# A change to a kernel

A Trainium2 kernel in Tile. Each change is traced through the code before it is run; then its result is given, and at the end why.

## The inputs

From the reference program:

~~~python
D_MODEL = 1024
BATCH = 1
SEQ = 256
DEPTH = 2
GRID_W = 64
CTX_LEN = 256
ROPE_BASE = 10000.0
N_MOD = 6
MLA_HEADS = 8
MLA_Q_RANK = 256
MLA_KV_RANK = 128
MLA_NOPE = 64
MLA_ROPE = 32
MLA_V = 64
MLA_SCALE = (MLA_NOPE + MLA_ROPE) ** -0.5
Q_BLOCK = 128
RET_HEADS = 8
RET_DK = 64
RET_DV = 64
RET_CHUNK = 128
DN_HEADS = 8
DN_DK = 128
DN_DV = 128
DN_CONV = 5
DN_CHUNK = 64
PEER_HEADS = 8
PEER_KEYS = 128
PEER_N = PEER_KEYS * PEER_KEYS
PEER_QDIM = 256
PEER_TOPK = 16
PEER_BLOCK = 128
DEEPNORM_ALPHA = (2 * DEPTH) ** 0.25
DEEPNORM_BETA = (8 * DEPTH) ** -0.25
N_EVEN = (DEPTH + 1) // 2
N_ODD = DEPTH // 2
AR_SIZES = (MLA_Q_RANK, MLA_KV_RANK, MLA_ROPE, RET_HEADS * RET_DK, RET_HEADS * RET_DK, RET_HEADS * RET_DV, RET_HEADS * RET_DV)
AR_IN = MLA_Q_RANK + MLA_KV_RANK + MLA_ROPE + 2 * RET_HEADS * RET_DK + 2 * RET_HEADS * RET_DV
AR_OUT = MLA_HEADS * MLA_V + RET_HEADS * RET_DV
DN_IN = 2 * DN_HEADS * DN_DK + 2 * DN_HEADS * DN_DV + 4 * DN_HEADS
~~~

The reference program's inputs, by name, type and shape:

~~~text
x: float32 [1, 256, 1024]
c: float32 [1, 1024]
ctx: float32 [1, 256, 1024]
c_ctx: float32 [1024]
ada_w: float32 [2, 1024, 6144]
ada_b: float32 [2, 6144]
ln1_g: float32 [2, 1024]
ln1_b: float32 [2, 1024]
ln2_g: float32 [2, 1024]
ln2_b: float32 [2, 1024]
ar_w_in: float32 [1, 1024, 2464]
mla_q_norm: float32 [1, 256]
mla_w_uq: float32 [1, 256, 768]
mla_kv_norm: float32 [1, 128]
mla_w_ukv: float32 [1, 128, 1024]
ret_gn_g: float32 [1, 512]
ar_w_out: float32 [1, 1024, 1024]
dn_w_in: float32 [1, 1024, 4128]
dn_conv: float32 [1, 5, 3072]
dn_a_log: float32 [1, 2, 8]
dn_dt_bias: float32 [1, 2, 8]
dn_norm_g: float32 [1, 128]
dn_w_out: float32 [1, 1024, 1024]
peer_w_q: float32 [2, 1024, 2048]
peer_k1: float32 [2, 8, 128, 128]
peer_k2: float32 [2, 8, 128, 128]
peer_u: float32 [2, 16384, 1024]
peer_v: float32 [2, 16384, 1024]
~~~

## The kernel

This version passes the check below. Parts that the changes do not touch are left out, as marked.

~~~python
# ... lines 1 to 6 stand in the diff
from concourse import mybir
F32 = mybir.dt.float32
F32R = mybir.dt.float32r
F16 = mybir.dt.float16
I32 = mybir.dt.int32
U32 = mybir.dt.uint32
AF = mybir.ActivationFunctionType
ALU = mybir.AluOpType
AX = mybir.AxisListType
PSUM = bass.MemoryType.PSUM
DRAM = bass.MemoryType.DRAM
P = 128
D = 1024
KD = D // P
T = 256
NTB = T // P
T2 = 2 * T
ALPHA = math.sqrt(2.0)
MLA_SCALE = 96.0 ** -0.5
NH = 8
NE = 128
TOPK = 16
OH = 16
WG = 32
# ... lines 31 to 36 stand in the diff
def _consts():
    c = {}
    c["ident"] = np.eye(P, dtype=np.float32)
    def rope(dim):
        n = dim // 4
        inv = 10000.0 ** (-np.arange(n, dtype=np.float64) / n)
        row = np.repeat(np.arange(T // 64), 64).astype(np.float64)
        col = np.tile(np.arange(64), T // 64).astype(np.float64)
        ang = np.concatenate([row[:, None] * inv, col[:, None] * inv], axis=-1)
        return np.cos(ang).T, np.sin(ang).T
    cos, sin = rope(32)
    cosf = np.concatenate([cos, cos])
    sinf = np.concatenate([-sin, sin])
    qt = np.zeros((P, 2 * T))
    qt[:64] = 1.0
    qt[64:96, :T] = 1.0
    qt[64:96, T:] = cosf
    qt[96:, T:] = sinf
    c["ropeq"] = qt.astype(np.float32)
    kt = np.zeros((P, 2 * T))
    kt[64:, :T] = 1.0
    kt[0:32, T:] = kt[32:64, T:] = sinf
    kt[64:96, T:] = kt[96:, T:] = cosf
    c["ropek"] = kt.astype(np.float32)
    cos, sin = rope(64)
    c["rcos"] = np.tile(np.concatenate([cos, cos]), (2, 1)).astype(np.float32)
    c["rsin"] = np.tile(np.concatenate([-sin, sin]), (2, 1)).astype(np.float32)
    perm = np.zeros((P, P), np.float32)
    for m in range(P):
        perm[(m // 64) * 64 + (m % 64 + 32) % 64, m] = 1.0
    c["perm"] = perm
    lg = np.log1p(-np.exp2(-5.0 - np.arange(NH)))[:, None, None]
    t = np.arange(T, dtype=np.float64)
    dself = np.exp(np.abs(t[None, :] - t[:, None])[None] * lg) * 0.125
    dctx = (np.exp((T + t[None, :] - t[:, None])[None] * lg) + np.exp((T - t[None, :] + t[:, None])[None] * lg)) * 0.125
    def lay(d):
        return np.ascontiguousarray(d.reshape(NH, NTB, P, T).transpose(0, 2, 1, 3)).astype(np.float32)
    c["dself"], c["dctx"] = lay(dself), lay(dctx)
    blk = np.zeros((P, P), np.float32)
    blk[:64, :64] = blk[64:, 64:] = 1.0 / 64
    c["blk"] = blk
    half = np.zeros((P, 2), np.float32)
    half[:64, 0] = half[64:, 1] = 1.0
    c["half"] = half
    i = np.arange(P)
    c["gt"] = (i[:, None] > i[None, :]).astype(np.float32)
    c["le"] = (i[:, None] <= i[None, :]).astype(np.float32)
    c["lt"] = (i[:, None] < i[None, :]).astype(np.float32)
    c["ge"] = (i[:, None] >= i[None, :]).astype(np.float32)
    q = i // 32
    c["own"] = (q[:, None] == np.arange(4)[None, :]).astype(np.float32)
    c["par"] = (q[:, None] % 2 == np.arange(2)[None, :]).astype(np.float32)
    c["nxt"] = np.stack([(q[:, None] + s == np.arange(4)[None, :]) & (q[:, None] % 2 == (1 - s) // 2) for s in (1, -1)], 1).astype(np.float32)
    return c
SMALL = {"ident": [P], "gt": [P], "le": [P], "lt": [P], "ge": [P], "own": [4], "par": [2], "nxt": [2, 4], "half": [2],
         "ada_c": [2, 6, KD], "ln_c": [2, 2, 2, KD], "q_norm": [2], "kv_norm": [1], "gn_g": [4],
         "dn_conv": [24, 5], "dn_al": [16], "dn_dt": [16], "dn_ng": [1]}
def _kmaj(w):
    k, n = w.shape
    return np.ascontiguousarray(w.reshape(k // P, P, n).transpose(1, 0, 2))
def _chunks(w):
    k, n = w.shape
    return np.ascontiguousarray(w.reshape(k // P, P, n // P, P).transpose(2, 1, 0, 3))
def _bcast(v):
    return np.ascontiguousarray(np.broadcast_to(v[None, :], (P, v.shape[0])))
def _cols(v):
    return np.ascontiguousarray(v.reshape(-1, P).T)
def layout(i):
    i = {k: np.asarray(v) for k, v in i.items()}
    a = {}
    x = np.concatenate([i["ctx"][0], i["x"][0]])
    a["x"] = np.ascontiguousarray(x.reshape(4, P, D).transpose(1, 0, 2))
    a["xT"] = _kmaj(np.ascontiguousarray(x.T))
    a["cc"] = np.ascontiguousarray(np.stack([_cols(i["c_ctx"]), _cols(i["c"][0])], -1))
    a["c_row"] = np.ascontiguousarray(np.broadcast_to(np.stack([i["c_ctx"], i["c"][0]]), (P, 2, D)))
    a["ada_w"] = np.ascontiguousarray(i["ada_w"][0, :, :2 * D].reshape(KD, P, 4, 512).transpose(2, 1, 0, 3))
    a["ada_t"] = np.ascontiguousarray(i["ada_w"].transpose(0, 2, 1).reshape(2, 6, KD, P, D))
    a["ada_c"] = np.ascontiguousarray(i["ada_b"].reshape(2, 6, KD, P).transpose(3, 0, 1, 2))
    for n in ("ln1_g", "ln1_b", "ln2_g", "ln2_b"):
        a[n] = np.stack([_bcast(i[n][l]) for l in range(2)])
    a["ln_c"] = np.ascontiguousarray(np.stack([np.stack([np.stack([_cols(i[f"ln{w}_{z}"][l]) for z in "gb"], 1) for w in (1, 2)], 1) for l in range(2)], 1))
    w = i["ar_w_in"][0]
    kr = w[:, 384:416]
    sw = np.concatenate([kr[:, 16:], kr[:, :16]], 1)
    wt = np.concatenate([w[:, :384], sw, sw, kr, kr, w[:, 416:1440], w[:, 1952:2464]], 1)
    a["ar_in"] = _chunks(wt)
    a["ar_rv"] = _kmaj(w[:, 1440:1952])
    uq = i["mla_w_uq"][0].reshape(256, NH, 96)
    r = uq[:, :, 64:]
    uq = np.concatenate([uq, r[:, :, 16:], r[:, :, :16]], -1)
    a["uq"] = _kmaj(uq.reshape(256, NH * P))
    ukv = i["mla_w_ukv"][0]
    a["uk"] = np.ascontiguousarray(ukv)
    a["uv"] = np.ascontiguousarray(ukv.reshape(P, NH, P)[:, :, 64:].reshape(P, 512))
    a["q_norm"] = _cols(i["mla_q_norm"][0])
    a["kv_norm"] = _cols(i["mla_kv_norm"][0])
    a["gn_g"] = _cols(i["ret_gn_g"][0])
    a["ar_out"] = _kmaj(i["ar_w_out"][0])
    w = i["dn_w_in"][0]
    a["dn_in"] = _chunks(w[:, :4096])
    a["dn_ab"] = _kmaj(w[:, 4096:])
    a["dn_conv"] = np.ascontiguousarray(i["dn_conv"][0].reshape(5, 24, P).transpose(2, 1, 0))
    a["dn_al"] = _bcast(i["dn_a_log"][0].reshape(16))
    a["dn_dt"] = _bcast(i["dn_dt_bias"][0].reshape(16))
    a["dn_ng"] = _cols(i["dn_norm_g"][0])
    a["dn_out"] = _kmaj(i["dn_w_out"][0])
    a["p_wq"] = np.stack([_chunks(i["peer_w_q"][l]) for l in range(2)])
    k12 = np.stack([i["peer_k1"], i["peer_k2"]], 2)
    a["p_k"] = np.ascontiguousarray(k12.transpose(0, 4, 1, 2, 3).reshape(2, P, 16, P))
    a["p_u"] = np.ascontiguousarray(i["peer_u"].reshape(2, NE, P, KD, P).transpose(0, 1, 4, 3, 2))
    a["p_v"] = np.ascontiguousarray(i["peer_v"].reshape(2, NE, P, D))
    a.update(_consts())
    a["small"] = np.concatenate([a.pop(n).reshape(P, -1) for n in SMALL], 1)
    return a
def weave(*gens, until=None, steps=1):
    live = list(gens)
    while live:
        for g in list(live):
            if next(g, live) is live:
# ... lines 156 to 170 stand in the diff
    def tile(self, shape, dtype, tag=None, **kw):
        pool, tag, bufs = self.other.get(tag, (self.pool, tag, kw.pop("bufs", None)))
        return pool.tile(shape, dtype, tag=tag, **{**kw, "bufs": bufs})
class Model:
    def __init__(self, nc, tc, a, dbg=None):
        self.nc, self.tc, self.a = nc, tc, a
        self.dbg = dbg or (lambda *x: None)
        self.n = 0
    def pool(self, es, name, bufs=1, space=None, side="left"):
        kw = {} if space is None else {"space": space}
        return es.enter_context(self.tc.tile_pool(name=name, bufs=bufs, side=side, reuse_waits="tile", **kw))
    def mm(self, out, l, r, start=True, stop=True):
        self.nc.tensor.matmul(out, l, r, start=start, stop=stop)
    def mm3(self, out, ls, rs, start, stop):
        m = self.mm
        m(out, ls[0], rs[0], start, False)
        m(out, ls[0], rs[1], False, False)
        m(out, ls[1], rs[0], False, stop)
    def split(self, pool, x, shape, tag, bufs=None, eng=None, hi_eng="act"):
        nc = self.nc
        self.n += 1
        hi = pool.tile(shape, F32R, tag=tag + "h", name=f"{tag}h{self.n}", bufs=bufs)
        lo = pool.tile(shape, F32R, tag=tag + "l", name=f"{tag}l{self.n}", bufs=bufs)
        if hi_eng == "act":
            nc.scalar.activation(hi, x, AF.Copy)
        else:
            nc.vector.tensor_copy(hi, x)
        (eng or nc.vector).tensor_sub(lo, x, hi.bitcast(F32))
        return hi, lo
    def consts(self, es):
        nc = self.nc
        p = self.const = self.pool(es, "const")
        small = p.tile([P, sum(int(np.prod(s)) for s in SMALL.values())], F32, name="small")
        nc.sync.dma_start(small, self.a["small"])
        self.c, at = {}, 0
        for n, s in SMALL.items():
            v = small[:, at:at + int(np.prod(s))]
            at += int(np.prod(s))
            if len(s) > 1:
                names = [f"d{i}" for i in range(len(s))]
                v = v.rearrange(f"p ({' '.join(names)}) -> p {' '.join(names)}", **dict(zip(names, s)))
            self.c[n] = v
        ones = p.tile([P, P], F32, name="c_ones")
        nc.vector.memset(ones, 1.0)
        self.c["ones"] = ones
        it = p.tile([P, P], F16, name="c_iota")
        nc.gpsimd.iota(it, pattern=[[1, P]], base=0, channel_multiplier=0, allow_small_or_imprecise_dtypes=True)
        self.c["iota"] = it
        for nm, v in (("e5", 1e-5), ("e6", 1e-6)):
            t = p.tile([P, 1], F32, name="c_" + nm)
            nc.vector.memset(t, v)
            self.c[nm] = t
        self.mod = {}
        for l in range(2):
            for m in range(6):
                self.mod[l, m] = p.tile([P, KD, 2], F32, name=f"mod{l}{m}")
    def ada_first(self, pool, ps, xT):
        nc = self.nc
        cc = pool.tile([P, KD, 2], F32, name="cc")
        nc.sync.dma_start(cc, self.a["cc"])
        nc.scalar.activation(cc, cc, AF.Silu)
        for m in range(2):
            rows = pool.tile([2, D], F32, tag="adar", name=f"adar{m}", bufs=1)
            for h in range(2):
                g = 2 * m + h
                o = ps.tile([P, 512], F32, tag="ps", name=f"adap{g}")
                for k0 in range(0, KD, 4):
                    w = pool.tile([P, 4, 512], F32, tag="adaw", name=f"adaw{g}{k0}", bufs=3)
                    nc.sync.dma_start(w, self.a["ada_w"][g, :, k0:k0 + 4, :])
                    for k in range(4):
                        self.mm(o[:2, :], cc[:, k0 + k, :], w[:, k, :], k0 + k == 0, k0 + k == KD - 1)
                nc.scalar.copy(rows[:, h * 512:(h + 1) * 512], o[:2, :])
                nc.scalar.dma_start(xT[:, 2 * g:2 * g + 2, :], self.a["xT"][:, 2 * g:2 * g + 2, :])
            o = ps.tile([P, KD, 2], F32, tag="ps", name=f"adat{m}")
            for k in range(KD):
                self.mm(o[:, k, :], rows[:, k * P:(k + 1) * P], self.c["ident"][:2, :2])
            b = self.c["ada_c"][:, 0, m, :].unsqueeze(2).broadcast_to([P, KD, 2])
            nc.vector.scalar_tensor_tensor(self.mod[0, m], o, float(m), b, ALU.add, ALU.add)
    def silu_rows(self, pool):
        t = pool.tile([P, 2, D], F32, name="c_row")
        self.nc.gpsimd.dma_start(t, self.a["c_row"])
        self.nc.scalar.activation(t, t, AF.Silu)
        self.crow = t
    def ada_unit(self, pool, l, m, k, streams):
        nc = self.nc
        self.n += 1
        w = pool.tile([P, D], F32, tag="adat", name=f"adat{l}{m}{k}", bufs=2)
        nc.sync.dma_start(w, self.a["ada_t"][l, m, k])
        for s in streams:
            j = pool.tile([P, D], F16, tag="adaj", name=f"adaj{l}{m}{k}{s}", bufs=1)
            acc = self.mod[l, m][:, k, s:s + 1]
            nc.vector.tensor_tensor_reduce(j, w, self.crow[:, s, :], op0=ALU.mult, op1=ALU.add, scale=1.0, scalar=self.c["ada_c"][:, l, m, k:k + 1], accum_out=acc)
            if m in (1, 4):
                nc.vector.tensor_scalar_add(acc, acc, 1.0)
    def gate_row(self, pool, ps, l, m, s):
        nc = self.nc
        t = pool.tile([P, D], F32, name=f"gate{l}{m}{s}")
        for h in range(2):
            o = ps.tile([P, 512], F32, tag="ps", name=f"adag{l}{m}{s}{h}")
            for k in range(4):
                self.row_bcast(pool, o[:, k * P:(k + 1) * P], self.mod[l, m][:, h * 4 + k, s:s + 1])
            nc.scalar.copy(t[:, h * 512:(h + 1) * 512], o)
        return t
    def row_bcast(self, pool, out, col):
        self.n += 1
        g = pool.tile([P, P], F32, tag="gcol", name=f"gcol{self.n}", bufs=3)
        self.nc.vector.tensor_scalar_mul(g, self.c["ones"], col)
        self.mm(out, g, self.c["ident"])
    def rstd(self, out, x, scale, eps):
        self.nc.scalar.activation(out, x, AF.Sqrt, bias=self.c[eps][:x.shape[0], :], scale=scale)
        self.nc.vector.reciprocal(out, out)
    def rstd_steps(self, pool, out, x, scale, eps, tag):
        nc, V = self.nc, self.nc.vector
        self.n += 1
        a, y, z = (pool.tile(out.shape, F32, tag=tag + n, name=f"{tag}{n}{self.n}", bufs=2) for n in "ayz")
# ... lines 286 to 293 stand in the diff
    def norm_rows(self, pool, l, which, tag=None):
        rows = []
        for z in "gb":
            t = pool.tile([P, D], F32, name=f"l{z}{l}{which}", **({"tag": tag, "bufs": 2} if tag else {}))
            self.nc.gpsimd.dma_start(t, self.a[f"ln{which}_{z}"][l])
            rows.append(t)
        return rows
    def gates(self, pool, ps, l, which, streams):
        return {s: self.gate_row(pool, ps, l, 2 if which == 1 else 5, s) for s in streams}
    def norm(self, pool, x, ys, gate, z=None):
        nc = self.nc
        self.n += 1
        n = self.n
        t = pool.tile([P, D], F32, tag="lnz", name=f"lnz{n}", bufs=2)
        st = pool.tile([P, 2, 6], F32, tag="lnst", name=f"lnst{n}", bufs=2)
        for h in range(2):
            sl = slice(h * 512, (h + 1) * 512)
            nc.vector.tensor_mul(t[:, sl], ys[h], gate[:, sl])
            if z is None:
                nc.vector.scalar_tensor_tensor(t[:, sl], x[:, sl], ALPHA, t[:, sl], ALU.mult, ALU.add)
            else:
                nc.vector.tensor_add(t[:, sl], t[:, sl], z[:, sl])
            nc.vector.bn_stats(st[:, h, :], t[:, sl])
        mv = pool.tile([P, 2], F32, tag="lnmv", name=f"lnmv{n}", bufs=2)
        nc.vector.bn_aggr(mv, st)
        rs = pool.tile([P, 2], F32, tag="lnrs", name=f"lnrs{n}", bufs=2)
        self.rstd(rs[:, :1], mv[:, 1:2], 1.0, "e5")
        nc.vector.scalar_tensor_tensor(rs[:, 1:], mv[:, 0:1], -1.0, rs[:, :1], ALU.mult, ALU.mult)
        nc.scalar.activation(x, t, AF.Identity, bias=rs[:, 1:], scale=rs[:, :1])
    def affine(self, eng, x, rows):
        eng.tensor_mul(x, x, rows[0])
        eng.tensor_add(x, x, rows[1])
    def modulate(self, pool, ps, l, m, x, s, hs, i0, ln):
        nc = self.nc
        sl = slice(i0 * P, (i0 + 2) * P)
        g, b = (self.c["ln_c"][:, ln[0], ln[1] - 1, z, :] for z in range(2))
        sc = pool.tile([P, KD], F32, tag="msc", name=f"msc{l}{m}{s}", bufs=2)
        sh = pool.tile([P, KD], F32, tag="msh", name=f"msh{l}{m}{s}", bufs=2)
        nc.vector.tensor_mul(sc, self.mod[l, m + 1][:, :, s], g)
        nc.vector.tensor_mul(sh, self.mod[l, m + 1][:, :, s], b)
        nc.vector.tensor_add(sh, sh, self.mod[l, m][:, :, s])
        for k in range(KD):
            self.n += 1
            o = ps.tile([P, 512], F32, tag="ps", name=f"xt{self.n}")
            for i in range(2):
                nc.tensor.transpose(o[:, i * P:(i + 1) * P], x[2 * s + i][:, k * P:(k + 1) * P], self.c["ident"])
            t = pool.tile([P, T], F32, tag="hf", name=f"hf{self.n}", bufs=3)
            nc.vector.tensor_scalar(t, o[:, :T], sc[:, k:k + 1], sh[:, k:k + 1], ALU.mult, ALU.add)
            nc.scalar.copy(hs[0][:, k, sl], t)
            (nc.gpsimd if k % 2 else nc.vector).tensor_sub(hs[1][:, k, sl], t, hs[0][:, k, sl].bitcast(F32))
    def norm_modulate(self, pool, ps, ln, mod, x, streams, ys, gates, hs, zs=None):
        l, m = mod
        def norms(s, y):
            for tb in (2 * s, 2 * s + 1):
                self.norm(pool, x[tb], y[tb], gates[s], zs and zs[tb])
        y = {2 * streams[0] + i: ys(2 * streams[0] + i) for i in range(2)}
        norms(streams[0], y)
        for i, s in enumerate(streams):
# ... lines 352 to 357 left out
    def mixer0(self, open_x, open_h):
        nc, a, c = self.nc, self.a, self.c
        es, eq, eh, ew, ep = (ExitStack() for _ in range(5))
# ... lines 361 to 494 left out
        with ExitStack() as e2:
# ... lines 496 to 502 left out
            weave(low(), pipe([key()] + [ret_proj(j) for j in range(4, 16)], 2), units())
            weave(ret_v())
# ... lines 505 to 625 left out
        rest = pipe([retain(hp) for hp in range(4)], 2)
        weave(pipe([attend(h) for h in range(NH)], 3), until=rest)
        ea.close()
        with ExitStack() as e2:
            p = self.pool(e2, "m0o", 1, side="right")
            w = []
            for k in range(KD):
# ... lines 633 to 635 left out
                next(rest, None)
            weave(rest)
# ... lines 638 to 651 left out
            rows = self.gates(p, ps, 0, 1, (0, 1))
# ... lines 653 to 660 left out
    def route(self, l, hs, parts, ps, first, pd, early):
# ... lines 662 to 666 left out
        V = p.tile([P, nb, NH, 2, TOPK], F32, name=f"V{l}")
        I = p.tile([P, nb, NH, 2, TOPK], U32, name=f"I{l}")
        SC = p.tile([P, nb, NH, TOPK], F32, name=f"SC{l}")
        J = p.tile([P, nb, NH, TOPK], U32, name=f"J{l}")
# ... lines 671 to 718 left out
        def choose(part):
            pr = pipe([project(part, j) for j in range(16)], 2)
            for _ in range(2 * AHEAD):
                next(pr)
                yield
            tp = chain.from_iterable(top(part, j) for j in range(16))
            while True:
# ... lines 726 to 731 left out
        gates, iT, gT = [None] * nb, [None] * nb, [None] * nb
        def decode(part):
            tbs = parts[part]
            n = len(tbs)
            M = n * NH * TOPK
            t0, u = slice(tbs[0], tbs[0] + n), f"{l}{part}"
            g = p.tile([P, n * NH, TOPK], F32, tag="g", bufs=min(2, len(parts)), name="g" + u)
            SCv = SC[:, t0].rearrange("p b h k -> p (b h) k")
            nc.vector.tensor_sub(g, SCv, SCv[:, :, 0:1].broadcast_to([P, n * NH, TOPK]))
            nc.scalar.activation(g, g, AF.Exp)
            gs = p.tile([P, n * NH], F32, tag="gs", bufs=min(2, len(parts)), name="gs" + u)
# ... lines 743 to 745 left out
            nc.vector.tensor_mul(g, g, gs.unsqueeze(2).broadcast_to([P, n * NH, TOPK]))
# ... lines 747 to 763 left out
            If = p.tile([P, n, NH, 2, TOPK], F16, tag="If", bufs=min(2, len(parts)), name="If" + u)
            nc.vector.tensor_copy(If, I[:, t0])
            for i, tb in enumerate(tbs):
                gates[tb] = g[:, i * NH:(i + 1) * NH, :], ra[:, i * P:(i + 1) * P], rb[:, i * P:(i + 1) * P], If[:, i]
        def slots(tb):
            t = f"{l}{tb}"
            g, ra, rb, If = gates[tb]
            tr = ps.tile([P, 512], F32, tag="ps", name="tr" + t)
            for n, r in enumerate((ra, rb)):
# ... lines 773 to 776 left out
                eh = eq.rearrange("p (h k) a -> p h k a", h=NH)
                nc.vector.tensor_tensor(eh, eh, If[:, :, n, :].unsqueeze(2).broadcast_to([P, NH, TOPK, 16]), ALU.mult)
# ... lines 779 to 821 left out
        for part, tbs in enumerate(parts):
            weave(work)
# ... lines 824 to 828 left out
            for _ in range(lead):
# ... lines 830 to 832 left out
            for i, tb in enumerate(tbs):
                if i + 1 < len(tbs):
                    slots(tbs[i + 1])
                weave(spread(tb, *SHARE[part + 1 == len(parts)]), until=work)
        weave(work)
        es.close()
        return wd
    class Dense:
# ... lines 841 to 844 left out
        def early(self, es, ps):
            self.pg = self.m.pool(es, f"gelu{self.l}", 1)
            return chain.from_iterable(self.act(c, ps, "ps") for c in range(self.ring))
# ... lines 848 to 860 left out
        def run(self, wd, done, pool, psa, psv, fill, sums=None, ready=None):
# ... lines 862 to 897 left out
            for c0 in [*range(0, NE - 2 * G, G), NE - 2 * G]:
                group = []
                for c in range(c0, c0 + G if c0 < NE - 2 * G else NE):
                    if c >= done:
                        weave(self.act(c, psa, "act", False))
# ... lines 903 to 918 left out
    def deltanet(self, hs, next_h, open_x, ahead, xt, ps):
# ... lines 920 to 926 left out
        vd = self.dram.tile([4, P, NH, P], F32, name="vd")
        p = self.pool(es, "dn", 1, side=side)
        kT = p.tile([P, NH, T2], F32, name="kT")
        sm = {n: p.tile([P, 4, 16], F32, name=n) for n in ("g", "beta", "negc", "sfx", "tot")}
        ew = ExitStack()
        pv = self.pool(ew, "dnv", 2)
# ... lines 933 to 938 left out
        def gates(pw, pv):
            w = pv.tile([P, KD, 32], F32, tag="wab", name="wab", bufs=1)
            nc.sync.dma_start(w, a["dn_ab"])
            ws = self.split(pv, w, [P, KD, 32], "ab", bufs=1)
            al, dt = c["dn_al"], c["dn_dt"]
            nc.scalar.activation(al, al, AF.Exp)
            nc.vector.tensor_scalar_mul(al, al, -1.0)
            xa, xb, y, t2 = (pw.tile([P, 4, 16], F32, name="sp" + n, bufs=1) for n in "abcd")
            o = ps.tile([P, 512], F32, tag="ps", name="abp")
            for k in range(KD):
                self.mm3(o[:32, :], (ws[0][:, k, :], ws[1][:, k, :]), (hs[0][:, k, :], hs[1][:, k, :]), k == 0, k == KD - 1)
            ab = pw.tile([32, 4, P], F32, name="abT", bufs=1)
            nc.scalar.copy(ab, o[:32, :].rearrange("p (b t) -> p b t", b=4))
            yield
            o = ps.tile([P, 4, 32], F32, tag="ps", name="abt")
            for tb in range(4):
                nc.tensor.transpose(o[:, tb, :], ab[:, tb, :], c["ident"][:32, :32])
            nc.vector.tensor_add(xa, o[:, :, :16], dt.unsqueeze(1).broadcast_to([P, 4, 16]))
            nc.scalar.activation(xb, o[:, :, 16:], AF.Exp, scale=-1.0)
            nc.vector.tensor_scalar_add(xb, xb, 1.0)
            nc.vector.reciprocal(sm["beta"], xb)
            nc.vector.tensor_scalar_mul(t2, xa, -1.0)
            nc.vector.tensor_tensor(y, xa, t2, ALU.min)
            nc.scalar.activation(y, y, AF.Exp)
            nc.vector.tensor_scalar_add(t2, y, 2.0)
            nc.vector.reciprocal(t2, t2)
            nc.vector.tensor_mul(y, y, t2)
            nc.vector.tensor_mul(t2, y, y)
            f = sm["g"]
            nc.vector.memset(f, 2.0 / 17)
            for n in range(15, 0, -2):
                nc.vector.tensor_mul(f, f, t2)
                nc.vector.tensor_scalar_add(f, f, 2.0 / n)
            nc.vector.tensor_mul(f, f, y)
            nc.vector.scalar_tensor_tensor(f, xa, 0.0, f, ALU.max, ALU.add)
            nc.vector.tensor_mul(f, f, al.unsqueeze(1).broadcast_to([P, 4, 16]))
            for _ in range(8):
                yield
            for n, (mf, mb) in (("negc", ("le", "ge")), ("sfx", ("gt", "lt")), ("tot", ("ones", "ones"))):
                o = ps.tile([P, 512], F32, tag="ps", name="ds" + n)
                ov = o[:, :64].rearrange("p (b u) -> p b u", b=4)
                for d, m in enumerate((mf, mb)):
                    self.mm(ov[:, :, d * 8:d * 8 + 8], c[m], sm["g"][:, :, d * 8:d * 8 + 8])
                nc.scalar.activation(sm[n], ov, AF.Exp)
            nc.vector.tensor_scalar_mul(sm["negc"], sm["negc"], -1.0)
        cw = c["dn_conv"]
        def heads(kind, h0, pool, bufs):
            n = f"{kind}{h0}"
            t0 = T if kind in (0, 3) else 0
            ns = 1 if kind in (0, 3) else 2
            N = T2 - t0
            nb = N // P
            if kind < 3:
                cv = pool.tile([P, 2, N], F32, tag="cv", name="cv" + n, bufs=bufs)
            for i in range(2):
                j = kind * 8 + h0 + i
                ws = weights(a["dn_in"][j], f"{j}")
                o = ps.tile([P, 512], F32, tag="ps", name=f"dz{j}")
                step = T if kind == 1 and h0 < 4 else N
                for s in range(0, N, step):
                    sl = slice(t0 + s, t0 + s + step)
                    for k in range(KD):
                        self.mm3(o[:, s:s + step], (ws[0][:, k, :], ws[1][:, k, :]), (hs[0][:, k, sl], hs[1][:, k, sl]), k == 0, k == KD - 1)
                if kind == 3:
                    t = pv.tile([P, N], F32, tag="gt", name=f"gt{j}", bufs=2)
                    nc.scalar.activation(t, o[:, :N], AF.Tanh, scale=0.5)
                    nc.vector.scalar_tensor_tensor(gT[:, h0 + i, :], t, 1.0, o[:, :N], ALU.add, ALU.mult)
                    yield
                    continue
                xp = pv.tile([P, 2, T + 4], F32, tag="xp", name=f"xp{j}")
                nc.vector.memset(xp[:, :, 0:2], 0.0)
                nc.vector.memset(xp[:, :, T + 2:], 0.0)
                nc.scalar.copy(xp[:, :ns, 2:T + 2], o[:, :N].rearrange("p (s t) -> p s t", s=ns))
                co = cv[:, i, :].rearrange("p (s t) -> p s t", s=ns)
                nc.scalar.activation(co, xp[:, :ns, 0:T], AF.Copy, scale=cw[:, j, 0:1])
                for q in range(1, 5):
                    nc.vector.scalar_tensor_tensor(co, xp[:, :ns, q:q + T], cw[:, j, q:q + 1], co, ALU.mult, ALU.add)
                if i == 0:
# ... lines 1017 to 1027 stand in the diff
                    for tb in range(4):
                        nc.tensor.transpose(o[:, tb, :], cv[:, i, tb * P:(tb + 1) * P], c["ident"])
                    nc.scalar.mul(st[:, i], o, 0.5)
                    nc.sync.dma_start(vd[:, :, h0 + i, :].rearrange("b p d -> p b d"), st[:, i])
# ... lines 1032 to 1037 stand in the diff
                    self.mm(o[:, i * nb + tb:i * nb + tb + 1], sq[:, i, tb * P:(tb + 1) * P], c["ones"][:, :1])
            r = pv.tile([P, 2, nb], F32, tag=f"r{nb}", name="dr" + n, bufs=3)
            self.rstd_steps(pv, r, o[:, :2 * nb].rearrange("p (i b) -> p i b", i=2), 1.0, 4e-6, f"r{nb}")
            yield
            for i in range(2):
                h = h0 + i
                o = ps.tile([P, 512], F32, tag="ps", name=f"qb{n}{i}")
                for tb in range(nb):
                    self.row_bcast(pv, o[:, tb * P:(tb + 1) * P], r[:, i, tb:tb + 1])
                if kind == 0:
                    nc.vector.scalar_tensor_tensor(qT[:, h, :], cv[:, i, :], P ** -0.5, o[:, :T], ALU.mult, ALU.mult)
                else:
                    nc.vector.tensor_mul(kT[:, h, :], cv[:, i, :], o)
        def decay(pool, tg, h0, d, n, tag, bufs):
            mr, ml = (("le", "gt"), ("ge", "lt"))[d]
            u = slice(d * 8 + h0, d * 8 + h0 + 4)
            rg = pool.tile([P, 4, P], F32, tag="rg", name="rg" + n, bufs=2)
            nc.gpsimd.tensor_tensor(rg, c[mr].unsqueeze(1).broadcast_to([P, 4, P]), sm["g"][:, tg, u].unsqueeze(2).broadcast_to([P, 4, P]), ALU.mult)
            o = ps.tile([P, 512], F32, tag="ps", name="gd" + n)
            self.mm(o, c[ml], rg.rearrange("p u i -> p (u i)"))
            E = pool.tile([P, 4, P], F32, tag=tag, name="E" + n, bufs=bufs)
            nc.scalar.activation(E, o.rearrange("p (u i) -> p u i", u=4), AF.Exp)
            nc.gpsimd.tensor_mul(E, E, c[mr].unsqueeze(1).broadcast_to([P, 4, P]))
            return E, rg
        class Inverse:
            pass
        def inv_rows(I, h0):
            I.sc1 = self.dram.tile([32, P, 32], F32, name=f"sc1{h0}")
            I.sc2 = self.dram.tile([32, P, 32], F32, name=f"sc2{h0}")
            for tg in range(4):
                tsl = slice(tg * P, (tg + 1) * P)
                es4 = [decay(pi, tg, h0, d, f"{tg}{h0}{d}", "E", 2)[0] for d in range(2)]
                yield
                kk = ps.tile([P, 4, P], F32, tag="ps", name=f"kk{tg}{h0}")
                for i in range(4):
                    self.mm(kk[:, i, :], kT[:, h0 + i, tsl], kT[:, h0 + i, tsl])
                for d in range(2):
                    for i in range(4):
                        ui = d * 8 + h0 + i
                        nc.vector.scalar_tensor_tensor(I.BT[:, tg, d * 4 + i, :], kk[:, i, :], sm["beta"][:, tg, ui:ui + 1], es4[d][:, i, :], ALU.mult, ALU.mult)
                dg = pi.tile([P, 8, 32], F32, tag="dg", name=f"dg{tg}{h0}", bufs=2)
                db = pi.tile([P, 4, 32], F32, tag="db", name=f"db{tg}{h0}", bufs=2)
                for b in range(4):
                    sl = slice(b * 32, b * 32 + 32)
                    nc.scalar.copy(dg[sl, :4], I.BT[sl, tg, :4, sl])
                    nc.scalar.copy(db[sl], I.BT[sl, tg, 4:, sl])
                nc.vector.transpose(dg[:, 4:].rearrange("p u c -> p (u c)"), db.rearrange("p u c -> p (u c)"))
                nc.sync.dma_start(I.sc1[tg * 8:(tg + 1) * 8].rearrange("u p c -> p u c"), dg)
                yield
        def inv_solve(I, h0):
            L = pi.tile([P, 32, 32], F32, tag="sv", name=f"L{h0}", bufs=5)
            nc.sync.dma_start(L.rearrange("p r c -> p (r c)"), I.sc1.rearrange("m (b r) c -> (m b) (r c)", b=4))
            Tt = pi.tile([P, 32, 32], F32, tag="sv", name=f"Tt{h0}", bufs=5)
            nc.gpsimd.memset(Tt, 0.0)
            nc.gpsimd.memset(Tt.rearrange("p r c -> p (r c)")[:, ::33], 1.0)
            tm = pi.tile([P, 32, 32], F32, tag="sv", name=f"tm{h0}", bufs=5)
            for b in range(31):
                n, m = b + 1, 31 - b
                tv = tm.rearrange("p r c -> p (r c)")[:, :n * m].rearrange("p (r c) -> p r c", r=n)
                nc.vector.tensor_tensor(tv, L[:, b:b + 1, b + 1:].broadcast_to([P, n, m]), Tt[:, :n, b:b + 1].broadcast_to([P, n, m]), ALU.mult)
                nc.vector.tensor_sub(Tt[:, :n, b + 1:], Tt[:, :n, b + 1:], tv)
                if b % 3 == 2:
                    yield
            nc.sync.dma_start(I.sc2.rearrange("m (b r) c -> (m b) (r c)", b=4), Tt.rearrange("p r c -> p (r c)"))
            r1 = I.r1 = pi.tile([P, 4, 8, 32], F32, tag="sv", name=f"r1{h0}", bufs=5)
            nc.sync.dma_start(r1.rearrange("p b u c -> p (b u) c"), I.sc2.rearrange("m p c -> p m c"))
            yield
            yield
            r2 = I.r2 = pi.tile([P, 4, 8, 32], F32, tag="sv", name=f"r2{h0}", bufs=5)
            nc.vector.transpose(r2.rearrange("p b u c -> p (b u c)"), r1.rearrange("p b u c -> p (b u c)"))
        def inv_join(I, h0, tg, d):
            TD, TX = ((I.r2, I.r1)[z][:, tg, d * 4:d * 4 + 4, :] for z in (d, 1 - d))
            BT = I.BT[:, tg, d * 4:d * 4 + 4, :]
            u0 = d * 8 + h0
            u = slice(u0, u0 + 4)
            n = f"{h0}{tg}{d}"
            def ji(b, w):
                j, i = slice(b, b + w), slice(b + w, b + 2 * w)
                return (i, j) if d else (j, i)
            def spread(out, x, mask):
                w = mask.shape[1]
                nc.vector.tensor_tensor(out.rearrange("p u (b c) -> p u b c", c=32), x, mask.unsqueeze(1).unsqueeze(3).broadcast_to([P, 4, w, 32]), ALU.mult)
            O = pj.tile([P, 4, P], F32, tag="O", name="O" + n, bufs=4)
            spread(O, BT.rearrange("p u (b c) -> p u b c", c=32), c["nxt"][:, d, :])
            spread(X[:, tg, u, :], TX.unsqueeze(2).broadcast_to([P, 4, 4, 32]), c["own"])
            TC = pj.tile([P, 4, 64], F32, tag="TC", name="TC" + n, bufs=6)
            spread(TC, TD.unsqueeze(2).broadcast_to([P, 4, 2, 32]), c["par"])
            yield
            Y = pj.tile([P, 4, 32], F32, tag="Y", name="Y" + n, bufs=3)
            o = ps.tile([P, 4, 32], F32, tag="ps", name="y" + n)
            for q in range(4):
                self.mm(o[:, q, :], O[:, q, :], TD[:, q, :])
            nc.scalar.copy(Y, o)
            yield
            o = ps.tile([P, 4, P], F32, tag="ps", name="x" + n)
            o2 = ps.tile([P, 4, 32], F32, tag="ps", name="t" + n)
            for q in range(4):
                self.mm(o2[:, q, :], X[:, tg, u0 + q, :], Y[:, q, :])
                self.mm(o[:32, q, :], Y[:, q, :], X[:, tg, u0 + q, :])
            for b in (0, 64):
                j, i = ji(b, 32)
                cc = slice(32, 64) if d else slice(0, 32)
                nc.vector.tensor_scalar_mul(TC[i, :, cc], o2[i, :, :], -1.0)
                nc.scalar.mul(X[j, tg, u, i], o[:32, :, i], -1.0)
            yield
            j, i = ji(0, 64)
            Y = pj.tile([P, 4, 64], F32, tag="Y2", name="Z" + n, bufs=3)
            o = ps.tile([P, 4, 64], F32, tag="ps", name="yy" + n)
            for q in range(4):
                self.mm(o[i, q, :], BT[j, q, i], TC[j, q, :])
            nc.scalar.copy(Y[i], o[i])
            yield
            o = ps.tile([P, 4, 64], F32, tag="ps", name="xx" + n)
            for q in range(4):
                self.mm(o[j, q, :], Y[i, q, :], X[i, tg, u0 + q, i])
            nc.scalar.mul(X[j, tg, u, i], o[j], -1.0)
        def joins(I, h0):
            return pipe([inv_join(I, h0, tg, d) for tg in range(4) for d in range(2)], 6)
# ... lines 1156 to 1167 stand in the diff
        ew.close()
        h = next_h()
        ex = ExitStack()
        pc = self.pool(ex, "dnc", 1)
        S = pc.tile([P, 16, P], F32, name="S")
        X = pc.tile([P, 4, 16, P], F32, name="X")
        def queries(tb, h0):
            tg = 2 + tb
            es4 = []
            for d in range(2):
                n = f"q{tb}{h0}{d}"
                u = slice(d * 8 + h0, d * 8 + h0 + 4)
                E, rg = decay(px, tg, h0, d, n, "E", 3)
                es4.append(E)
                o = ps.tile([P, 512], F32, tag="ps", name="gr" + n)
                self.mm(o, c["ones"], rg.rearrange("p u i -> p (u i)"))
                nc.scalar.activation(QD[:, tb, u, :], o.rearrange("p (u i) -> p u i", u=4), AF.Exp)
                nc.gpsimd.tensor_mul(QD[:, tb, u, :], QD[:, tb, u, :], qT[:, h0:h0 + 4, tb * P:(tb + 1) * P])
                yield
            qk = ps.tile([P, 4, P], F32, tag="ps", name=f"qk{tb}{h0}")
            for i in range(4):
                self.mm(qk[:, i, :], kT[:, h0 + i, tg * P:(tg + 1) * P], qT[:, h0 + i, tb * P:(tb + 1) * P])
            for d in range(2):
                u = slice(d * 8 + h0, d * 8 + h0 + 4)
                nc.vector.tensor_mul(AT[:, tb, u, :], qk, es4[d])
            yield
        def recur(s, d, h0):
            for step in range(NTB):
                tb = step if d == 0 else NTB - 1 - step
                tg = 2 * s + tb
                tsl = slice(tg * P, (tg + 1) * P)
                u0 = d * 8 + h0
                u = slice(u0, u0 + 4)
                n = f"{s}{step}{d}{h0}"
                zero = s == 0 and step == 0
                last = s == 1 and step == NTB - 1
                if not last:
                    o = ps.tile([P, 4, P], F32, tag="ps", name="kt" + n)
                    for q in range(4):
                        nc.tensor.transpose(o[:, q, :], kT[:, h0 + q, tsl], c["ident"])
                    kd = pc.tile([P, 4, P], F32, tag="kd", name="kd" + n, bufs=4)
                    nc.vector.tensor_mul(kd, o, sm["sfx"][:, tg, u].unsqueeze(2).broadcast_to([P, 4, P]))
                vt = pc.tile([P, 4, P], F32, tag="vt", name="vt" + n, bufs=4)
                nc.sync.dma_start(vt, vd[tg, :, h0:h0 + 4, :])
                if zero:
                    R = vt
                else:
                    o = ps.tile([P, 4, P], F32, tag="ps", name="ks" + n)
                    for q in range(4):
                        self.mm(o[:, q, :], kT[:, h0 + q, tsl], S[:, u0 + q, :])
                    R = pc.tile([P, 4, P], F32, tag="R", name="R" + n, bufs=3)
                    for q in range(4):
                        nc.vector.scalar_tensor_tensor(R[:, q, :], o[:, q, :], sm["negc"][:, tg, u0 + q:u0 + q + 1], vt[:, q, :], ALU.mult, ALU.add)
                    yield
                o = ps.tile([P, 4, P], F32, tag="ps", name="tr" + n)
                for q in range(4):
                    self.mm(o[:, q, :], X[:, tg, u0 + q, :], R[:, q, :])
                vn = pc.tile([P, 4, P], F32, tag="vn", name="vn" + n, bufs=4)
# ... lines 1226 to 1249 left out
        weave(inv_solve(IB, 4), until=ja, steps=2)
        weave(ja)
        weave(joins(IB, 4), *[recur(0, d, 0) for d in range(2)])
        ei.close()
        ex2 = ExitStack()
        oT = self.pool(ex2, "dnot", 1, side=side).tile([P, NH, T], F32, name="oT")
# ... lines 1256 to 1258 left out
        weave(*[recur(0, d, 4) for d in range(2)], pipe([queries(tb, h0) for h0 in (0, 4) for tb in range(NTB)], 2))
        weave(*[recur(1, d, h0) for h0 in (0, 4) for d in range(2)])
# ... lines 1261 to 1270 left out
        yh = po.tile([P, NH, T], F32R, name="yh", bufs=1)
        yl = po.tile([P, NH, T], F32R, name="yl", bufs=1)
        gate = self.gates(pn, ps, 1, 1, (1,))
# ... lines 1274 to 1303 left out
        weave(pipe([gated(h) for h in range(0, NH, 2)], 3))
# ... lines 1305 to 1309 left out
def build(nc, tc, a, out, dbg=None, upto="all"):
    es = ExitStack()
    with es:
# ... lines 1313 to 1356 left out
        def prepare():
            ea.close()
            kept.update(m.gates(m.pool(ed, "ln0", 1, side="right"), psm, 0, 2, (0, 1)))
# ... lines 1360 to 1384 left out
        with ed:
# ... lines 1386 to 1394 left out
            gates = m.gates(pn, psm, 1, 2, (1,))
# ... lines 1396 to 1400 left out
            for tb in range(2):
                m.norm(pn, x[2 + tb], last(tb), gates[1])
# ... lines 1403 to 1407 left out
def kernel(**inputs):
    import concourse.bacc as bacc
    from concourse.bass_utils import run_bass_kernel_spmd
    nc = bacc.Bacc("TRN2", target_bir_lowering=False, num_devices=1)
    arrays = layout(inputs)
    aps = {n: nc.dram_tensor(n, v.shape, mybir.dt.from_np(v.dtype), kind="ExternalInput").ap() for n, v in arrays.items()}
    out = nc.dram_tensor("out_0_dram", (T, D), F32, kind="ExternalOutput").ap()
# ... lines 1415 to 1418 left out
~~~

## The check

Each version is built for the chip and then run in the instruction-level simulator with its race detector on. The run must end, and the outputs must be finite and agree with the reference within bounds. A version can fail by a data race, a semaphore race, a deadlock, NaN or inf, wrong values, a read of memory that it has not written, or a refusal by the build. The simulator fills memory that was never written with NaN and refuses most reads of bytes that still belong to an earlier tile. Tile gives a tile its slot at its first write; tiles of one tag take their slots in the order in which the code first writes them, while other ready work may be reordered; a deadlock over slots is found when the kernel is built.

## Change 1, to the kernel above

~~~diff
--- before.py
+++ after.py
@@ -1,6 +1,6 @@
 import math
 from contextlib import ExitStack
-from itertools import chain
+from itertools import chain, count
 import numpy as np
 import concourse.bass as bass
 import concourse.tile as tile
@@ -31,6 +31,7 @@
 WC = 4
 EARLY = 14
 LEAD = 15
+KLEAD = 15
 SHARE = (4, 13), (5, 12)
 SB = 2
 AHEAD = 1
@@ -156,15 +157,21 @@
                 live.remove(g)
         for _ in range(steps if until is not None else 0):
             next(until, None)
-def pipe(gens, width):
+def pipe(gens, width, every=1):
     gens, live = list(gens), []
-    while gens or live:
-        if gens and len(live) < width:
+    for n in count():
+        if not gens and not live:
+            return
+        if gens and len(live) < width and n % every == 0:
             live.append(gens.pop(0))
         for g in live[::-1]:
             if next(g, live) is live:
                 live.remove(g)
             yield
+def after(n, gen):
+    for _ in range(n):
+        yield
+    yield from gen
 class Tags:
     def __init__(self, pool, **other):
         self.pool, self.other = pool, other
@@ -286,8 +293,8 @@
         V.tensor_scalar(a, x, scale, eps, ALU.mult, ALU.add)
         V.tensor_single_scalar(z.bitcast(U32), a.bitcast(U32), 1, ALU.logical_shift_right)
         V.tensor_scalar(y.bitcast(U32), z.bitcast(U32), -1.0, float(0x5F3759DF), ALU.mult, ALU.add)
-        for i in range(4):
-            o = out if i == 3 else y
+        for i in range(3):
+            o = out if i == 2 else y
             V.tensor_mul(z, y, y)
             V.scalar_tensor_tensor(z, z, -0.5, a, ALU.mult, ALU.mult)
             V.scalar_tensor_tensor(o, z, 1.5, y, ALU.add, ALU.mult)
@@ -1017,11 +1024,12 @@
                     yield
             if kind == 3:
                 return
+            yield
             t = pv.tile([P, 2, N], F32, tag="sq", name="dth" + n, bufs=2)
             nc.scalar.activation(t, cv, AF.Tanh, scale=0.5)
             nc.vector.scalar_tensor_tensor(cv, t, 1.0, cv, ALU.add, ALU.mult)
-            yield
             if kind == 2:
+                yield
                 st = pv.tile([P, 2, 4, P], F32, tag="sq", name="vst" + n, bufs=2)
                 for i in range(2):
                     o = ps.tile([P, 4, P], F32, tag="ps", name=f"dtr{n}{i}")
@@ -1032,6 +1040,7 @@
                 return
             sq = pv.tile([P, 2, N], F32, tag="sq", name="dsq" + n, bufs=2)
             nc.scalar.activation(sq, cv, AF.Square)
+            yield
             o = ps.tile([P, 512], F32, tag="ps", name="dss" + n)
             for i in range(2):
                 for tb in range(nb):
@@ -1156,12 +1165,12 @@
         IA, IB = Inverse(), Inverse()
         with ExitStack() as ek:
             pk = self.pool(ek, "dnk", 1, side=side)
-            weave(pipe([heads(1, h0, pk, 4) for h0 in range(0, NH, 2)], 4), gates(pk, pv))
+            rest = pipe([heads(kind, h0, pv, 3) for kind in (3, 2, 0) for h0 in range(0, NH, 2)], 3, 2)
+            weave(pipe([heads(1, h0, pk, 4) for h0 in range(0, NH, 2)], 4, 2), gates(pk, pv), until=after(KLEAD, rest))
         ei = ExitStack()
         pi = self.pool(ei, "dni", 1, side=side)
         for I, h0 in ((IA, 0), (IB, 4)):
             I.BT = pi.tile([P, 4, 8, P], F32, name=f"BT{h0}")
-        rest = pipe([heads(kind, h0, pv, 3) for kind in (3, 2, 0) for h0 in range(0, NH, 2)], 3)
         weave(inv_rows(IA, 0), until=rest, steps=1)
         weave(inv_solve(IA, 0), inv_rows(IB, 4), until=rest, steps=1)
         weave(rest)
~~~

### Trace

**Step 1. The hunks in order.**
- Import: `count` is added.
- `KLEAD = 15` is a new constant.
- `pipe(gens, width, every=1)`: admits a generator only when `n % every == 0`, with `n` counting sweeps.
- `after(n, gen)`: a new generator with `n` empty yields, then `yield from gen`.
- `rstd_steps`: three Newton rounds in place of four; tags a/y/z.
- `heads`: the yield before `dth` moves ahead of the tanh, `kind == 2` gains one before `vst`, and q/k heads get one between `dsq` and the `dss` matmuls; tag "sq", bufs 2, and tag "cv".
- Schedule: `rest` is built before the key weave, runs inside it as `until=after(KLEAD, rest)`, and continues in the later weaves. It writes `gT`, `vd` and `qT`.

**Step 2. `pipe`: can it stall or drop a head?**
With `every=2`, sweep 0 admits head 0 and sweep 1 admits none. If `live` is empty on an odd `n`, that sweep yields nothing and the next admits. It returns only when both lists are empty. With `every=1`, `n % 1 == 0` always, so the other callers behave as before. Nothing is dropped here.

**Step 3. `rstd_steps`: is the accuracy lost?**
The bit-trick seed is off by about 3.4e-2. Newton gives about 1.5·e² each round: 1.8e-3, 4.7e-6, then 3e-11, below fp32 rounding. `o = out if i == 2 else y` writes `out` on the last round of `range(3)`, so `out` is still written. The count is consistent.

**Step 4. Tag "sq" with two slots: can a head hold a slot while others take both?**
In a key head the segments are: (1) i=0 projection and convolution up to the yield under `if i == 0`; (2) i=1 up to the new yield; (3) tanh into `dth`, update of `cv`, `dsq`; (4) `dss` matmuls and `rstd_steps`; (5) `row_bcast` and the write of `kT`. `dsq` is held from segment 3 to 4. Heads enter two sweeps apart, so in the sweep where head A runs 3, head B runs 1; then A runs 4 and B runs 2; only then does B run 3. No other key head first-writes a "sq" tile between `dsq` and its matmuls. `dth` is consumed in the segment that writes it. If kind 3 heads run beside them, they return at `if kind == 3: return`, before "sq". Order of first writes and releases agrees, so no slot cycle appears.

**Step 5. How far does `until` advance during the key weave?**
There are four key heads with five `next` calls each (four yields plus the finishing call). `pipe` yields after every `next`, the finishing one included, so it yields 20 times. Each `weave` round takes one step of each live generator, then one `next(until, None)`. Round 21 finds the pipe exhausted. `gates` lasts only 10 steps (1 + 8 yields and the end). So `until` gets 21 calls: 15 empty ones and 6 that enter `rest`.

Those six, by hand, with width 3, every 2: sweep 0: heads(3,0) i=0. Sweep 1: heads(3,0) i=1. Sweep 2: heads(3,2) i=0, then heads(3,0) returns. Sweep 3: heads(3,2) i=1. Sweep 4: heads(3,4) i=0. This writes `gT[:, 0]` to `gT[:, 4]`. No kind 2 or kind 0 head has been entered.

**Step 6. Is `rest` still alive after that weave?**
The wrapper `after(KLEAD, rest)` is an unnamed argument; its only references are in the call and `weave`'s `until`. When `weave` returns, the wrapper is suspended inside `yield from gen`, and its last reference goes. Python finalises a suspended generator by `close()`, and a generator suspended in `yield from` first closes the generator it delegates to. Thus `close()` reaches `rest`, the pipe itself. `GeneratorExit` is raised at the `yield` in `pipe`; no `try` there catches it, and `pipe` ends for good. The name `rest` still refers to the object, but it is finished.

Had the wrapper still been among its first 15 yields, the inner generator would have been untouched; Step 5 shows it is six steps past them.

**Step 7. What do the later uses of `rest` do?**
`weave(inv_rows(IA, 0), until=rest, steps=1)` calls `next(until, None)`, which returns `None` silently. The next weave does likewise. `weave(rest)` does `next(g, live) is live` at once and removes it. No error is raised. Never emitted: heads(3,4) i=1, heads(3,6), all of kind 2 and all of kind 0.

**Step 8. Who reads what those heads should have written?**
`vd` is the DRAM tile declared by `self.dram.tile([4, P, NH, P], F32, name="vd")`. Its only printed writer is `nc.sync.dma_start(vd[:, :, h0 + i, :]...)` under `kind == 2`, which never runs. `recur(0, d, 0)` executes `nc.sync.dma_start(vt, vd[tg, :, h0:h0 + 4, :])`, then with `zero` true takes `R = vt` straight into the matmul with `X`. So the first consumer reads DRAM nobody wrote.

`qT`'s printed writer is the `kind == 0` `scalar_tensor_tensor`; `queries` reads `qT[:, h0:h0 + 4, ...]` on GpSimd and in `qk`. `gT[:, 5:]` likewise misses its writes by the kind 3 heads; its reader is in left-out lines. A first access that is a read also leaves `vd` without a slot, since a slot comes at the first write.

**Step 9. Remaining places.**
Moving `rest` earlier makes kind 3 use tag "gt" from `pv`, which is open until `ew.close()`. The allocation of `gT` is in left-out lines. `weights` is left out too. The moved yield for kind 2 keeps `vst` two slots, but those heads do not run. No added instruction puts an operand in a memory its engine cannot use; the additions are yields.

**Step 10. Weighing.**
The decisive fault is closure of `rest` by its wrapper, fixed by Python control flow and not by any schedule. Its effect, in trace order, is a load of `vd` with no write before it, then reads of `qT` without the kind 0 heads' writes. The simulator's NaN fill would carry NaN onward if such a read were let through, making E the second candidate; a builder objection to an unwritten tile is a third. The forecast is a failure by reading memory never written.

Verdict before the run: it reads memory that it has not written, or goes out of bounds (chance of passing: 4 in 100).

### Result

The version produced NaN or inf.

~~~text
NonfiniteError: vd_16175 has 65536 nan elements, 100%
~~~

## Trying a fix

Step 6 found this fault. The message's 65536 elements of `vd` are one `vt` load, 128 × 4 × 128, all NaN because no kind 2 head was emitted. The repair has to let `after` be discarded without closing `rest`; a plain `for` loop does not delegate `close()`.

~~~diff
--- before.py
+++ after.py
@@ -172,5 +172,6 @@
     for _ in range(n):
         yield
-    yield from gen
+    for _ in gen:
+        yield
 class Tags:
     def __init__(self, pool, **other):
~~~

Closing the wrapper now leaves `rest` suspended at its own `yield`, and the later weaves resume it, so `vd`, `qT` and the rest of `gT` are written before their readers. The new risk is that these heads run for the first time with `every=2` and three Newton rounds. The live `cv` tiles stay within three slots and those of "sq" within two. What remains is left-out code: `weights`, and likely where `gT` is allocated. A pass is expected. Chance of passing: 88 in 100.

The patched version passed the check.

The run confirms that `rest`, once it survives the first `weave`, supplies what the failing version left unwritten; the patched version was not run on a chip. The patch cures the fault: it adds no ordering and gives up no part of the change, keeping the early steps and the two-sweep spacing. `after` has no other printed use to mend. The sentence on what the repair "has to" do is too strict: a name that kept the wrapper alive until `weave(rest)` had run would also have left `rest` open.

## Why change 1 failed

The deciding rule comes from Python's generator semantics: closing a generator suspended in `yield from` also closes the generator it delegates to, whatever other names refer to that one. Before the change the same pipe was passed as `until=rest` with no wrapper, so the name held it open from one `weave` to the next.

A chip would be harmed: the value, query and some gate projections are missing from the program, so `vd` would hold stale bytes (not run).

The trace in hindsight. The cause was right, but the form was not: the forecast ended on a read of unwritten memory as the reported failure and ranked NaN second, while the checker reported the NaN contents of `vd`. Steps 5 and 6 decided it, and both hold. Step 1 is false where it says that `rest` "continues in the later weaves": by Step 6 it is closed when the key weave returns. Step 8 is false in holding it against `vd`, a DRAM tile, that the read leaves it "without a slot": the failing version built and ran far enough for `vd_16175` to be read. The missing writes of `qT` and `gT[:, 5:]` of Step 8 were not reported; in the patched version `rest` runs to the end and writes both. Step 9 left `weights` and the allocation of `gT` open, as left-out lines; the patched version passed with them as they stand.

To carry over. When a generator used in several places is wrapped in a `yield from` helper for one of them, count whether the wrapper has entered the inner generator when its last reference goes; if so, the inner one is closed and later `next(..., None)` calls hide it.
